# A change to a kernel

A Trainium2 kernel in Tile. Each change is traced through the code before it is run; then its result is given, and at the end why.

## The reference

~~~python
import jax, jax.numpy as jnp
from jax import lax
import numpy as np
D_MODEL = 1024
BATCH = 1
SEQ = 512
DEPTH = 2
SC_WIDTH = D_MODEL // 2
SC_KERNEL = 3
MLA_HEADS = 8
MLA_NOPE = 64
MLA_ROPE = 32
MLA_V = 64
MLA_Q_RANK = 384
MLA_KV_RANK = 256
ROPE_BASE = 10000.0
Q_BLOCK = 128
IN_COLS = 3 * SC_WIDTH + MLA_Q_RANK + MLA_KV_RANK + MLA_ROPE
MIX_WIDTH = SC_WIDTH + MLA_HEADS * MLA_V
CONF_KERNEL = 31
CONF_WIDTH = D_MODEL
D_FF = 4 * D_MODEL
N_EVEN = (DEPTH + 1) // 2
N_ODD = DEPTH // 2
EPS = 1e-6
kernel_name = "hybrid_shortconv_mla_conformer_encoder"
def rms_norm(x, g):
    xf = x.astype(jnp.float32)
    y = xf * lax.rsqrt(jnp.mean(xf * xf, axis=-1, keepdims=True) + EPS)
    return (y * g.astype(jnp.float32)).astype(x.dtype)
def layer_norm(x, g, b):
    xf = x.astype(jnp.float32)
    mu = jnp.mean(xf, axis=-1, keepdims=True)
    var = jnp.mean(jnp.square(xf - mu), axis=-1, keepdims=True)
    y = (xf - mu) * lax.rsqrt(var + EPS)
    return (y * g.astype(jnp.float32) + b.astype(jnp.float32)).astype(x.dtype)
def depthwise_conv(x, w):
    k = w.shape[0]
    return lax.conv_general_dilated(
        x, w[:, None, :].astype(x.dtype), window_strides=(1,),
        padding=[(k // 2, k // 2)], dimension_numbers=('NWC', 'WIO', 'NWC'),
        feature_group_count=x.shape[-1])
def apply_rope(x, cos, sin):
    half = x.shape[-1] // 2
    xf = x.astype(jnp.float32)
    x1, x2 = xf[..., :half], xf[..., half:]
    out = jnp.concatenate([x1 * cos - x2 * sin, x2 * cos + x1 * sin], axis=-1)
    return out.astype(x.dtype)
def block_attention(q, k, v):
    b, s, h, dq = q.shape
    nblk = s // Q_BLOCK
    qb = q.reshape(b, nblk, Q_BLOCK, h, dq).transpose(1, 0, 2, 3, 4)
    kf = k.astype(jnp.float32)
    scale = dq ** -0.5
    def one_block(q_blk):
        sc = jnp.einsum('bqhd,bkhd->bhqk', q_blk.astype(jnp.float32), kf) * scale
        p = jax.nn.softmax(sc, axis=-1)
        return jnp.einsum('bhqk,bkhd->bqhd', p.astype(v.dtype), v)
    o = lax.map(one_block, qb)
    return o.transpose(1, 0, 2, 3, 4).reshape(b, s, h * v.shape[-1])
def parallel_conv_mla(h, positions, w_in, sc_kernel, q_norm, w_uq, kv_norm, w_ukv, w_out):
    b, s, _ = h.shape
    proj = h @ w_in
    cuts = [SC_WIDTH, 2 * SC_WIDTH, 3 * SC_WIDTH,
            3 * SC_WIDTH + MLA_Q_RANK, 3 * SC_WIDTH + MLA_Q_RANK + MLA_KV_RANK]
    gate_b, gate_c, xs, q_lat, kv_lat, k_rope = jnp.split(proj, cuts, axis=-1)
    y_a = gate_b * depthwise_conv(gate_c * xs, sc_kernel)
    q = (rms_norm(q_lat, q_norm) @ w_uq).reshape(b, s, MLA_HEADS, MLA_NOPE + MLA_ROPE)
    q_nope, q_pe = q[..., :MLA_NOPE], q[..., MLA_NOPE:]
    kv = (rms_norm(kv_lat, kv_norm) @ w_ukv).reshape(b, s, MLA_HEADS, MLA_NOPE + MLA_V)
    k_nope, v = kv[..., :MLA_NOPE], kv[..., MLA_NOPE:]
    half = MLA_ROPE // 2
    inv_freq = 1.0 / (ROPE_BASE ** (jnp.arange(half, dtype=jnp.float32) / half))
    ang = positions.astype(jnp.float32)[..., None] * inv_freq
    cos, sin = jnp.cos(ang), jnp.sin(ang)
    q_pe = apply_rope(q_pe, cos[:, :, None, :], sin[:, :, None, :])
    k_pe = apply_rope(k_rope, cos, sin)[:, :, None, :]
    q_full = jnp.concatenate([q_nope, q_pe], axis=-1)
    k_full = jnp.concatenate(
        [k_nope, jnp.broadcast_to(k_pe, (b, s, MLA_HEADS, MLA_ROPE))], axis=-1)
    y_b = block_attention(q_full, k_full, v)
    return jnp.concatenate([y_a, y_b], axis=-1) @ w_out
def conformer_conv(h, w_pw1, b_pw1, w_dw, b_dw, ln_g, ln_b, w_pw2, b_pw2):
    u = h @ w_pw1 + b_pw1
    a, g = jnp.split(u, 2, axis=-1)
    u = a * jax.nn.sigmoid(g)
    u = depthwise_conv(u, w_dw) + b_dw
    u = jax.nn.silu(layer_norm(u, ln_g, ln_b))
    return u @ w_pw2 + b_pw2
def squared_relu_mlp(h, w1, w2):
    return jnp.square(jax.nn.relu(h @ w1)) @ w2
def setup_inputs(seed: int = 0) -> dict:
    key = jax.random.key(seed)
    ks = jax.random.split(key, 24)
    def nrm(k, shape, fan_in):
        return jax.random.normal(k, shape, jnp.float32) * (fan_in ** -0.5)
    def gain(k, shape):
        return 1.0 + 0.05 * jax.random.normal(k, shape, jnp.float32)
    def bias(k, shape):
        return 0.02 * jax.random.normal(k, shape, jnp.float32)
    x = jax.random.normal(ks[0], (BATCH, SEQ, D_MODEL), jnp.float32)
    offsets = jax.random.randint(ks[1], (BATCH, 1), 0, SEQ, dtype=jnp.int32)
    positions = jnp.arange(SEQ, dtype=jnp.int32)[None, :] + offsets
    return {
        "x": x,
        "positions": positions,
        "sandwich_gains": gain(ks[2], (DEPTH, 4, D_MODEL)),
        "even_w_in": nrm(ks[3], (N_EVEN, D_MODEL, IN_COLS), D_MODEL),
        "even_sc_kernel": nrm(ks[4], (N_EVEN, SC_KERNEL, SC_WIDTH), SC_KERNEL),
        "even_q_norm": gain(ks[5], (N_EVEN, MLA_Q_RANK)),
        "even_w_uq": nrm(ks[6], (N_EVEN, MLA_Q_RANK, MLA_HEADS * (MLA_NOPE + MLA_ROPE)), MLA_Q_RANK),
        "even_kv_norm": gain(ks[7], (N_EVEN, MLA_KV_RANK)),
        "even_w_ukv": nrm(ks[8], (N_EVEN, MLA_KV_RANK, MLA_HEADS * (MLA_NOPE + MLA_V)), MLA_KV_RANK),
        "even_w_out": nrm(ks[9], (N_EVEN, MIX_WIDTH, D_MODEL), MIX_WIDTH),
        "odd_w_pw1": nrm(ks[10], (N_ODD, D_MODEL, 2 * CONF_WIDTH), D_MODEL),
        "odd_b_pw1": bias(ks[11], (N_ODD, 2 * CONF_WIDTH)),
        "odd_w_dw": nrm(ks[12], (N_ODD, CONF_KERNEL, CONF_WIDTH), CONF_KERNEL),
        "odd_b_dw": bias(ks[13], (N_ODD, CONF_WIDTH)),
        "odd_ln_g": gain(ks[14], (N_ODD, CONF_WIDTH)),
        "odd_ln_b": bias(ks[15], (N_ODD, CONF_WIDTH)),
        "odd_w_pw2": nrm(ks[16], (N_ODD, CONF_WIDTH, D_MODEL), CONF_WIDTH),
        "odd_b_pw2": bias(ks[17], (N_ODD, D_MODEL)),
        "mlp_w1": nrm(ks[18], (DEPTH, D_MODEL, D_FF), D_MODEL),
        "mlp_w2": nrm(ks[19], (DEPTH, D_FF, D_MODEL), D_FF),
    }
def reference(x, positions, sandwich_gains, even_w_in, even_sc_kernel, even_q_norm,
              even_w_uq, even_kv_norm, even_w_ukv, even_w_out, odd_w_pw1, odd_b_pw1,
              odd_w_dw, odd_b_dw, odd_ln_g, odd_ln_b, odd_w_pw2, odd_b_pw2,
              mlp_w1, mlp_w2):
    for i in range(DEPTH):
        g = sandwich_gains[i]
        j = i // 2
        h = rms_norm(x, g[0])
        if i % 2 == 0:
            m = parallel_conv_mla(h, positions, even_w_in[j], even_sc_kernel[j],
                                  even_q_norm[j], even_w_uq[j], even_kv_norm[j],
                                  even_w_ukv[j], even_w_out[j])
        else:
            m = conformer_conv(h, odd_w_pw1[j], odd_b_pw1[j], odd_w_dw[j], odd_b_dw[j],
                               odd_ln_g[j], odd_ln_b[j], odd_w_pw2[j], odd_b_pw2[j])
        x = x + rms_norm(m, g[1])
        h = rms_norm(x, g[2])
        x = x + rms_norm(squared_relu_mlp(h, mlp_w1[i], mlp_w2[i]), g[3])
    return x
_drawn_inputs = setup_inputs
def setup_inputs(seed=0):
    import zlib
    import numpy as np
    out = dict(_drawn_inputs(seed))
    spreads = {}
    factors = {'even_q_norm': 8.0,
     'even_kv_norm': 8.0,
     'odd_b_pw1': 5.112,
     'odd_b_dw': 2.779,
     'odd_ln_b': 5.453,
     'odd_b_pw2': 3.38}
    for name, (base, spread) in spreads.items():
        noise = np.random.default_rng([zlib.crc32(name.encode()), seed]).standard_normal(out[name].shape)
        drawn = base * np.exp(spread * noise) if base else spread * noise
        out[name] = __import__('jax').numpy.asarray(drawn.astype(out[name].dtype))
    for name, factor in factors.items():
        out[name] = (out[name] * factor).astype(out[name].dtype)
    return out
~~~

## The kernel

This version passes the check below. Parts that the changes do not touch are left out, as marked.

~~~python
from contextlib import ExitStack
import numpy as np
import concourse.bass as bass
import concourse.tile as tile
from concourse import mybir
from concourse._compat import with_exitstack
F32 = mybir.dt.float32
F32R = mybir.dt.float32r
I32 = mybir.dt.int32
AF = mybir.ActivationFunctionType
ALU = mybir.AluOpType
AX = mybir.AxisListType
P = 128
T = 512
D = 1024
NC = D // P
NB = T // P
H = 8
NOPE = 64
ROPE = 32
EPS = 1e-6
SCALE = float((NOPE + ROPE) ** -0.5)
CK = 31
HALO = CK // 2
UW = T + 2 * HALO + 2
# ... lines 26 to 33 stand in the diff
TWO_PI = 2.0 * np.pi
C1 = 6.28125
C2 = float(np.float32(np.round((TWO_PI - C1) * 2.0**21) / 2.0**21))
C3 = float(np.float32(TWO_PI - C1 - C2))
PI_DOWN = 3.1415925
V_GAIN = 0
V_QN = V_GAIN + 64
V_KVN = V_QN + 3
V_SC = V_KVN + 2
V_BPW1 = V_SC + 12
V_BDW = V_BPW1 + 16
V_LNG = V_BDW + 8
V_LNB = V_LNG + 8
V_BPW2 = V_LNB + 8
V_DW = V_BPW2 + 8
NV = V_DW + 8 * CK
K_ID = 0
K_SEL = 128
K_ONE = 256
K_FREQ = 257
K_HALF = 258
K_A = 259
K_B = 260
K_C = 261
NK = 262
class Seg:
# ... lines 60 to 72 stand in the diff
    def __getitem__(self, s):
        return self.t[:, s.start - self.lo : s.stop - self.lo]
@with_exitstack
def trunk(ctx: ExitStack, tc: tile.TileContext, a, out: bass.AP):
    nc = tc.nc
    cp = ctx.enter_context(tc.tile_pool(name="cp", bufs=1))
    wp = ctx.enter_context(tc.tile_pool(name="wp", bufs=1))
    ap = ctx.enter_context(tc.tile_pool(name="ap", bufs=1))
    sp = ctx.enter_context(tc.tile_pool(name="sp", bufs=1))
    pp = ctx.enter_context(tc.tile_pool(name="pp", bufs=1, space=bass.MemoryType.PSUM))
    uid = [0]
    scope = {}
    def new(pool, tag, bufs, w=T, dt=F32):
        uid[0] += 1
# ... lines 87 to 97 stand in the diff
        return new(pp, tag, BANKS[tag])
    def accum():
        scope["turn"] += 1
        return ps(scope["acc"][scope["turn"] % len(scope["acc"])])
    def misc():
        return ps("mi")
# ... lines 104 to 116 stand in the diff
    sel = kst[:, K_SEL : K_SEL + P]
    one = kst[:, K_ONE : K_ONE + 1]
    def col(i, n=1):
# ... lines 120 to 131 stand in the diff
        hi = new(pool, pre + "hi", bufs, STRIP, F32R)[:, :n]
# ... lines 133 to 144 stand in the diff
                out=lo, in0=src, scalar=scale, in1=hi.bitcast(F32), op0=ALU.mult, op1=ALU.subtract
            )
    def mm(acc, terms):
        n = len(terms)
        for i, ((sh, sl), (mh, ml)) in enumerate(terms):
# ... lines 150 to 173 stand in the diff
                self.parts.append(t)
# ... lines 175 to 189 stand in the diff
                    nc.tensor.matmul(
                        s[:bw, b : b + 1],
                        q[:, b * bw : (b + 1) * bw],
                        one,
                        start=i == 0,
                        stop=i == len(self.parts) - 1,
                    )
# ... lines 197 to 202 stand in the diff
        )
        nc.vector.tensor_scalar(
            out=r.bitcast(I32), in0=v.bitcast(I32), scalar1=-0.5, scalar2=float(0x5F3759DF),
            op0=ALU.mult, op1=ALU.add,
        )
        for _ in range(3):
            nc.vector.scalar_tensor_tensor(
                out=q, in0=r, scalar=-0.5, in1=r, op0=ALU.mult, op1=ALU.mult
            )
            nc.vector.tensor_tensor(out=q, in0=q, in1=v, op=ALU.mult)
# ... lines 213 to 218 stand in the diff
        for b, sl in seg.blocks():
            nc.tensor.matmul(
                o[:, sl],
                r[:, b : b + 1].to_broadcast([bw, P]),
                ident[:bw, :bw],
                start=True,
                stop=True,
            )
        return o[:, seg.sl]
# ... lines 228 to 252 stand in the diff
    G = 4
    def w1_strip(layer, g, m, **kw):
        return strip(a["w1"][layer, g * NC + m], **kw)
# ... lines 256 to 281 stand in the diff
                for seg in HALVES:
                    for m in range(NC):
                        up(ws[m], hs, hid[m], seg)
            else:
                for m in range(NC):
                    up(w1_strip(layer, g, m), hs, hid[m], FULL)
# ... lines 288 to 299 stand in the diff
        ycat=("ycat", 4 * NB, T), sqf=("ycat", 4 * NB, T), acc1f=("ycat", 4 * NB, T),
        pt=("pt", 4, 2 * T), pr=("pr", 4, T + 2), tq=("tq", 1, T),
    )
    warm = small(1)
    nc.vector.memset(warm, 0.0)
    nc.scalar.activation(warm, warm, AF.Copy)
    nc.sync.dma_start(vec[:, :V_QN], a["vecs"][:, :V_QN])
    xs = [Win(xt()) for _ in range(NC)]
# ... lines 308 to 314 stand in the diff
        for j in chunks:
            split_x(j)
    nc.sync.dma_start(kst, a["consts"])
    nc.sync.dma_start(vec[:, V_QN:], a["vecs"][:, V_QN:])
# ... lines 319 to 324 stand in the diff
    nc.vector.tensor_copy(ang, posi)
    nc.vector.tensor_scalar(
        out=ang, in0=ang, scalar1=kst[:, K_FREQ : K_FREQ + 1], scalar2=None, op0=ALU.mult
    )
    nc.vector.tensor_scalar(
        out=kk, in0=ang, scalar1=float(1.0 / TWO_PI), scalar2=MAGIC, op0=ALU.mult, op1=ALU.add
    )
    nc.vector.tensor_scalar(out=kk, in0=kk, scalar1=-MAGIC, scalar2=None, op0=ALU.add)
    for c in (C1, C2, C3):
        nc.vector.scalar_tensor_tensor(
            out=ang, in0=kk, scalar=-c, in1=ang, op0=ALU.mult, op1=ALU.add
# ... lines 336 to 339 left out
    nc.scalar.activation(kk, ang, AF.Sin, scale=kst[:, K_HALF : K_HALF + 1])
    nc.vector.tensor_scalar(
# ... lines 342 to 345 left out
        op0=ALU.mult,
        op1=ALU.add,
    )
    nc.vector.tensor_tensor(out=z, in0=z, in1=kk, op=ALU.mult)
    nc.vector.tensor_scalar(
        out=z, in0=z, scalar1=kst[:, K_C : K_C + 1], scalar2=None, op0=ALU.add
    )
    def spread_sb(r):
        t = xt()
        nc.scalar.activation(t, spread(r), AF.Copy)
        return t
    R0 = spread_sb(rstd(s0.done(), D))
    def latent(m0, n, gain, slot):
        lat, ss = [], Sum(n, FULL)
        for j in range(n):
            acc = linear(win[m0 + j] if m0 + j < len(win) else strip(a["win"][m0 + j]), hs)
# ... lines 362 to 367 stand in the diff
        return lat, rstd(ss.done(), n * P)
    ql, rq_c = latent(0, 3, V_QN, lambda: Win(new(ap, "x", NC, dt=F32R)))
    kvl, rkv_c = latent(3, 2, V_KVN, lambda: Win(mt(F32R)))
    acc = linear(strip(a["win"][5]), hs)
    tk, zr = tmp("ycat"), tmp("ycat")
    nc.vector.tensor_tensor(out=zr, in0=z, in1=R0, op=ALU.mult)
    nc.vector.tensor_tensor(out=tk, in0=acc, in1=zr, op=ALU.mult)
    kpe = misc()
    nc.tensor.matmul(kpe, sel, tk, start=True, stop=True)
    K = [(mt(F32R), mt(F32R)), (mt(F32R), mt(F32R))]
    for par in range(2):
        pr = slice(64 - 64 * par, 128 - 64 * par)
        split((K[par][0][pr, :], K[par][1][pr, :]), kpe[pr, :], nc.vector)
    def ypair():
        return Win(tmp("ycat", F32R)), Win(tmp("ycat", F32R))
    ya = []
    for i in range(4):
        accc = linear(strip(a["win"][6 + 3 * i]), hs)
        tcg = tmp("pr")[:, :T]
        nc.vector.tensor_tensor(out=tcg, in0=accc, in1=R0, op=ALU.mult)
        accx = linear(strip(a["win"][7 + 3 * i]), hs)
        cx = tmp("pr")
        nc.gpsimd.memset(cx[:, 0:1], 0.0)
        nc.gpsimd.memset(cx[:, T + 1 : T + 2], 0.0)
        tx = tmp("tq")
        nc.vector.tensor_tensor(out=tx, in0=accx, in1=R0, op=ALU.mult)
        nc.gpsimd.tensor_tensor(out=cx[:, 1 : T + 1], in0=tx, in1=tcg, op=ALU.mult)
        v = tmp("pr")[:, :T]
        nc.vector.tensor_scalar(
            out=v, in0=cx[:, 0:T], scalar1=col(V_SC + i * 3), scalar2=None, op0=ALU.mult
        )
        for k in (1, 2):
            nc.vector.scalar_tensor_tensor(
                out=v,
                in0=cx[:, k : k + T],
                scalar=col(V_SC + i * 3 + k),
                in1=v,
                op0=ALU.mult,
                op1=ALU.add,
            )
        accb = linear(strip(a["win"][8 + 3 * i]), hs)
        tb = tmp("pr")[:, :T]
        nc.vector.tensor_tensor(out=tb, in0=accb, in1=R0, op=ALU.mult)
        nc.gpsimd.tensor_tensor(out=v, in0=v, in1=tb, op=ALU.mult)
        h = ypair()
        split((h[0].t, h[1].t), v, nc.gpsimd)
        ya.append(h)
    rq = spread(rq_c)
    TE, TO = ht(), ht()
    nc.scalar.activation(TE[0:64, :], rq[0:64, :], AF.Copy)
    nc.scalar.activation(TO[64:128, :], rq[64:128, :], AF.Copy)
# ... lines 419 to 424 left out
        acc = ps("S")
# ... lines 426 to 440 left out
    for p in range(H // 2):
        acc = linear(strip(a["wk"][p]), kvl, acc=ps("pj"))
# ... lines 443 to 445 left out
        for par in range(2):
# ... lines 447 to 451 left out
            tq = tmp("tq")
            nc.vector.tensor_tensor(out=tq, in0=acc, in1=(TE, TO)[par], op=ALU.mult)
            split(Q, tq, nc.vector if h == 0 else nc.gpsimd)
            for seg in HALVES:
                PT = [tmp("pt", F32R).rearrange("p (k q) -> p k q", k=NB) for _ in range(2)]
                for b in range(seg.lo // P, seg.hi // P):
                    S = ps("S")
                    mm(S, [(tuple(t[:, b * P : (b + 1) * P] for t in Q), Kh)])
                    mx, sm = small(1), small(1)
                    nc.vector.reduce_max(out=mx, in_=S, axis=AX.X)
                    nc.vector.tensor_scalar(
                        out=mx, in0=mx, scalar1=-SCALE, scalar2=None, op0=ALU.mult
                    )
                    pr_ = tmp("pr")[:, :T]
                    nc.scalar.activation(pr_, S, AF.Exp, bias=mx, scale=SCALE, accum_out=sm)
                    nc.vector.reciprocal(sm, sm)
                    nc.vector.tensor_scalar(
                        out=pr_, in0=pr_, scalar1=sm, scalar2=None, op0=ALU.mult
                    )
                    tp = misc()
                    for kb in range(NB):
                        nc.tensor.transpose(
                            tp[:, kb * P : (kb + 1) * P], pr_[:, kb * P : (kb + 1) * P], ident
                        )
                    o = b * P - seg.lo
                    dst = tuple(t[:, :, o : o + P] for t in PT)
                    split(dst, tp.rearrange("p (k q) -> p k q", k=NB), nc.vector)
                o = ps("o")[:, seg.sl]
                mm(
                    o,
                    [
                        (
                            tuple(t[:, p * P : (p + 1) * P] for t in V[kb]),
                            tuple(t[:, kb, :] for t in PT),
# ... lines 486 to 489 left out
                split((yt[0].t[nr, seg.sl], yt[1].t[nr, seg.sl]), o[nr, :], nc.vector)
        yb.append(yt)
    ycat = ya + yb
    ws = [strip(a["wout"][m]) for m in range(NC)]
    ms = [Win(mt()) for _ in range(NC)]
    xs = [Win(xt()) for _ in range(NC)]
    for j in range(NC):
        load_x(xs[j], j)
    hs = [hpair() for _ in range(NC)]
    for seg in HALVES:
        ssum = Sum(NC, seg)
        for m in range(NC):
# ... lines 502 to 527 stand in the diff
            nc.gpsimd.memset(u[:, 0:HALO], 0.0)
            nc.gpsimd.memset(u[:, HALO + T : UW], 0.0)
        nc.vector.scalar_tensor_tensor(
            out=u[:, HALO + seg.lo : HALO + seg.hi],
            in0=acca,
            scalar=col(V_BPW1 + c),
            in1=tg,
# ... lines 535 to 652 stand in the diff
    return np.ascontiguousarray(
        w.reshape(k // P, P, m // P, P).transpose(2, 1, 0, 3).reshape(m // P, P, k)
    )
def _cols(v):
    return np.ascontiguousarray(v.reshape(-1, P).T)
def _consts():
    half = ROPE // 2
    inv = (1.0 / np.power(np.float32(10000.0), np.arange(half, dtype=np.float32) / half)).astype(np.float32)
    k = np.zeros((P, NK), np.float32)
    k[:, K_ID : K_ID + P] = np.eye(P)
    for m in range(P):
# ... lines 664 to 667 left out
    for p in range(P):
        j, s = p % 32, (p // 32) % 2
        k[p, K_FREQ] = inv[j % half]
        if s == 0:
            k[p, K_HALF], k[p, K_A], k[p, K_B], k[p, K_C] = 0.5, -2.0, 0.0, 1.0
        else:
            k[p, K_HALF], k[p, K_A], k[p, K_B], k[p, K_C] = 1.0, 0.0, (-1.0 if j < half else 1.0), 0.0
    return k
def _pack(i):
    i = {n: np.asarray(v) for n, v in i.items()}
    half = ROPE // 2
    swap = np.r_[half:ROPE, 0:half]
# ... lines 680 to 684 left out
    parts = [lat, kr2, kr2]
    for n in range(4):
        s = slice(n * P, (n + 1) * P)
        parts += [c[:, s], x[:, s], b[:, s]]
# ... lines 689 to 695 left out
    wk = np.ascontiguousarray(ukv[:, :, :NOPE].reshape(256, 512))
    wv = ukv[:, :, NOPE:].reshape(2, P, 512).transpose(1, 0, 2).reshape(P, 1024)
    dw = i["odd_w_dw"][0]
    vecs = [
# ... lines 700 to 702 left out
        i["even_sc_kernel"][0].reshape(3, 4, P).transpose(2, 1, 0).reshape(P, 12),
# ... lines 704 to 708 left out
        dw.reshape(CK, NC, P).transpose(2, 1, 0).reshape(P, NC * CK),
    ]
    w2 = i["mlp_w2"].reshape(2, 4, D, D)
    return {
        "xT": np.ascontiguousarray(i["x"][0].T),
# ... lines 714 to 716 left out
        "win": _blocks(np.concatenate(parts, axis=1)),
        "wq": _blocks(np.concatenate(heads, axis=1)),
        "wk": _blocks(wk),
        "wv": np.ascontiguousarray(wv),
        "wout": _blocks(i["even_w_out"][0]),
        "pw1": _blocks(i["odd_w_pw1"][0]),
        "pw2": _blocks(i["odd_w_pw2"][0]),
        "w1": np.stack([_blocks(i["mlp_w1"][n]) for n in range(2)]),
        "w2": np.stack([np.stack([_blocks(w2[n, g]) for g in range(4)]) for n in range(2)]),
    }
def kernel(**inputs):
    import concourse.bacc as bacc
    from concourse.bass_utils import run_bass_kernel_spmd
    nc = bacc.Bacc("TRN2", target_bir_lowering=False, num_devices=1)
    arrays, args = {}, {}
    for name, v in _pack(inputs).items():
        arrays[f"in_{name}"] = v
        args[name] = nc.dram_tensor(
# ... lines 735 to 741 stand in the diff
~~~

## The check

Each version is built for the chip and then run in the instruction-level simulator with its race detector on. The run must end, and the outputs must be finite and agree with the reference within bounds. A version can fail by a data race, a semaphore race, a deadlock, NaN or inf, wrong values, a read of memory that it has not written, or a refusal by the build. The simulator fills memory that was never written with NaN and refuses most reads of bytes that still belong to an earlier tile. Tile gives a tile its slot at its first write; tiles of one tag take their slots in the order in which the code first writes them, while other ready work may be reordered; a deadlock over slots is found when the kernel is built.

## Change 1, to the kernel above

~~~diff
--- before.py
+++ after.py
@@ -26,8 +26,23 @@
 STRIP = 1024
 N_W = 8
 N_RAW = 2
-CONV = [("pe", 0, 31), ("v", 1, 0, 240, 3), ("v", 2, 0, 240, 3), ("v", 1, 240, 512, 3), ("v", 2, 240, 512, 3), ("out", 0), ("pe", 3, 31), ("v", 4, 0, 512, 6), ("v", 5, 0, 512, 6), ("out", 3), ("pe", 7, 10), ("v", 6, 0, 256, 6), ("out", 7), ("v", 7, 0, 256, 4)]
-CONV_B = [("v", 6, 256, 512, 6), ("v", 7, 256, 512, 4)]
+FIRST = 1
+NEXT = 3
+PROGRAM = [('up', 'A', 0, 1), ('down', 'A', 0, 1), ('up', 'A', 0, 2), ('down', 'A', 0, 2), ('up', 'A', 0, 3), ('down', 'A', 0, 3), ('join0', 'A'), ('up', 'B', 0, 1), ('pw1', 'A', 0, 8), ('down', 'B', 0, 1), ('up', 'B', 0, 2), ('down', 'B', 0, 2), ('up', 'B', 0, 3), ('norm', 'A'), ('down', 'B', 0, 3), ('join0', 'B'), ('pw2', 'A'), ('pw1', 'B', 0, 3), ('join', 'A'), ('pw1', 'B', 3, 8), ('up', 'A', 1, 0), ('down', 'A', 1, 0), ('up', 'A', 1, 1), ('down', 'A', 1, 1), ('up', 'A', 1, 2), ('norm', 'B'), ('pw2', 'B'), ('join', 'B'), ('down', 'A', 1, 2), ('up', 'B', 1, 0), ('down', 'B', 1, 0), ('up', 'B', 1, 1), ('down', 'B', 1, 1), ('up', 'B', 1, 2), ('down', 'B', 1, 2)]
+LO = {('up', 'A', 0, 1): (2, 1), ('down', 'A', 0, 1): (2, 1), ('up', 'A', 0, 2): (2, 1), ('down', 'A', 0, 2): (2, 1), ('up', 'A', 0, 3): (2, 1), ('down', 'A', 0, 3): (2, 1)}
+CONV_A = [(0, 0)] * 8
+CONV_B = [(0, 0)] * 8
+TAP_US = 0.4
+GAP = 0.8
+PULL = (0, 1, 2, 0, 1)
+PULL_N = (0, 2, 1)
+FILL = {"up": 2.2, "down": 2.2, "first": 2.5, "sum": 1.9, "pw1": 4.7, "pw2": 2.2}
+DIAG_ACT = True
+AHEAD = 3
+RAW0 = 8
+MINW = 256
+HW = 272
+PAD = 16
 CHAIN = {"sq": 3, "acc1": 2, "t": 2, "t2": 2}
 BANKS = {"S": 3, "pj": 2, "o": 1, "mi": 2}
 MAGIC = 12582912.0
@@ -60,13 +75,15 @@
     def __init__(self, lo, hi, bw):
         self.lo, self.hi, self.bw = lo, hi, bw
         self.w, self.nb = hi - lo, (hi - lo) // bw
+        self.n = max(self.w, MINW)
     @property
     def sl(self):
         return slice(self.lo, self.hi)
     def blocks(self):
         return [(b, slice(self.lo + b * self.bw, self.lo + (b + 1) * self.bw)) for b in range(self.nb)]
 FULL = Seg(0, T, P)
-HALVES = (Seg(0, 256, P), Seg(256, T, P))
+HALVES = A, B = Seg(0, 256, P), Seg(256, T, P)
+A1, B1 = Seg(0, 272, 68), Seg(272, T, 120)
 class Win:
     def __init__(self, t, lo=0):
         self.t, self.lo = t, lo
@@ -87,11 +104,11 @@
         return pool.tile([P, w], dt, tag=tag, bufs=bufs, name=f"{tag}{uid[0]}")
     def phase(name, acc, **tags):
         pool = tc.tile_pool(name=name, bufs=1, reuse_waits="tile")
-        scope.update(sb=pool.__enter__(), tags=tags, acc=acc, turn=0, raws=0, sum=nc.vector)
+        scope.update(sb=pool.__enter__(), tags=tags, acc=acc, turn=0, raws=0, los=0, lo=(1, 0), sum=nc.vector, square=nc.vector)
         return pool
     def tmp(kind, dt=F32):
         if kind in CHAIN:
-            return new(ap, kind, CHAIN[kind], 256, dt)
+            return new(ap, kind, CHAIN[kind], HW, dt)
         tag, bufs, w = scope["tags"][kind]
         return new(scope["sb"], tag, bufs, w, dt)
     def ps(tag):
@@ -104,13 +121,13 @@
     def xt():
         return new(ap, "x", NC)
     def ht(dt=F32):
-        return new(ap, "h", 2 * NC, dt=dt)
+        return new(ap, "h", 2 * NC, T + PAD, dt=dt)[:, :T]
     def mt(dt=F32):
         return new(ap, "m", NC, dt=dt)
     def hpair():
-        return Win(ht(F32R)), Win(ht(F32R))
+        return tuple(Win(new(ap, "h", 2 * NC, T + PAD, dt=F32R)) for _ in range(2))
     def small(w=NB):
-        return new(sp, f"s{w}", 16, w)
+        return new(sp, f"s{w}", 8 if w == 1 else 12, w)
     kst = cp.tile([P, NK], F32, name="kst")
     vec = cp.tile([P, NV], F32, name="vec")
     ident = kst[:, K_ID : K_ID + P]
@@ -120,12 +137,12 @@
         return vec[:, i : i + n]
     def load_x(t, j):
         nc.sync.dma_start(t.t, a["xT"][j * P : (j + 1) * P, :])
-    def strip(src, eng=None, pool=None, extra=None):
+    def strip(src, pool=None, extra=None):
         n = src.shape[-1]
         pool, pre, bufs = (wp, "w", N_W) if extra is None else (scope["sb"], "e", extra)
         scope["raws"] += 1
         more = scope["tags"].get("raw")
-        if more and scope["raws"] % (N_RAW + more[1]) < more[1]:
+        if more and scope["raws"] > RAW0 and scope["raws"] % (N_RAW + more[1]) < more[1]:
             raw = tmp("raw")[:, :n]
         else:
             raw = new(wp, "raw", N_RAW, STRIP)[:, :n]
@@ -133,12 +150,18 @@
         lo = new(pool, pre + "lo", bufs, STRIP, F32R)[:, :n]
         nc.sync.dma_start(raw, src)
         nc.scalar.activation(hi, raw, AF.Copy)
-        (eng or nc.gpsimd).tensor_tensor(out=lo, in0=raw, in1=hi.bitcast(F32), op=ALU.subtract)
+        scope["los"] += 1
+        eng = nc.vector if scope["los"] % scope["lo"][0] < scope["lo"][1] else nc.gpsimd
+        eng.tensor_tensor(out=lo, in0=raw, in1=hi.bitcast(F32), op=ALU.subtract)
         return hi, lo
-    def split(dst, src, eng, scale=None):
+    def split(dst, src, eng, scale=None, late=None):
         hi, lo = dst
         nc.scalar.activation(hi, src, AF.Copy, scale=1.0 if scale is None else scale)
-        if scale is None:
+        if late is not None:
+            late.append(
+                lambda: eng.tensor_tensor(out=lo, in0=src, in1=hi.bitcast(F32), op=ALU.subtract)
+            )
+        elif scale is None:
             eng.tensor_tensor(out=lo, in0=src, in1=hi.bitcast(F32), op=ALU.subtract)
         else:
             nc.vector.scalar_tensor_tensor(
@@ -150,24 +173,49 @@
             nc.tensor.matmul(acc, sh, mh, start=i == 0, stop=False)
             nc.tensor.matmul(acc, sh, ml, start=False, stop=False)
             nc.tensor.matmul(acc, sl, mh, start=False, stop=i == n - 1)
-    def linear(w, xs, seg=FULL, acc=None):
-        acc = (accum() if acc is None else acc)[:, seg.sl]
+    def linear(w, xs, seg=FULL, acc=None, back=False, whole=False):
+        lo = seg.hi - seg.n if back else seg.lo
+        cols = slice(lo, lo + seg.n)
+        acc = (accum() if acc is None else acc)[:, : seg.n]
         wh, wl = w
         mm(
             acc,
             [
                 (
                     (wh[:, k * P : k * P + P], wl[:, k * P : k * P + P]),
-                    (x[0][seg.sl], x[1][seg.sl]),
+                    (x[0][cols], x[1][cols]),
                 )
                 for k, x in enumerate(xs)
             ],
         )
-        return acc
+        return acc if whole else acc[:, seg.lo - lo : seg.hi - lo]
+    late, convs, credit, turn = [], [], [0.0], [0]
+    def settle(keep=0):
+        while len(late) > keep:
+            late.pop(0)()
+    def fill(us):
+        if scope.get("pulling"):
+            return
+        credit[0] += us
+        while convs and credit[0] >= TAP_US:
+            credit[0] -= TAP_US
+            turn[0] += 1
+            conv = convs[turn[0] % min(len(convs), 2)]
+            if next(conv, None) is None:
+                convs.remove(conv)
+        if not convs:
+            credit[0] = min(credit[0], 0.0)
+    steps = []
+    def pull(n):
+        scope["pulling"] = True
+        while n and steps and not steps[0][0]:
+            steps.pop(0)[1]()
+            n -= 1
+        scope["pulling"] = False
     class Sum:
         def __init__(self, n, seg, eng=None):
             self.n, self.seg, self.eng = n, seg, eng or scope["sum"]
-            self.parts, self.i, self.own = [], 0, False
+            self.parts, self.i, self.n_sq, self.own = [], 0, 0, False
         def add(self, t, own=False):
             self.i += 1
             if self.i == 1 or self.i == self.n:
@@ -175,15 +223,17 @@
                 self.own = own
             else:
                 acc = self.parts[0]
-                dst = acc if self.own else tmp("acc1" if self.seg.w <= 256 else "acc1f")[:, : self.seg.w]
+                dst = acc if self.own else tmp("acc1" if self.seg.w <= HW else "acc1f")[:, : self.seg.w]
                 self.eng.tensor_tensor(out=dst, in0=acc, in1=t, op=ALU.add)
                 self.parts[0], self.own = dst, True
         def square(self, src):
-            first = self.i == 0 and self.n > 1
-            t = tmp(("acc1" if first else "sq") + ("" if self.seg.w <= 256 else "f"))[:, : self.seg.w]
+            first = self.n_sq == 0 and self.n > 1
+            self.n_sq += 1
+            t = tmp(("acc1" if first else "sq") + ("" if self.seg.w <= HW else "f"))[:, : self.seg.w]
             nc.scalar.activation(t, src, AF.Square)
-            self.add(t, first)
+            late.append(lambda: self.add(t, first))
         def done(self):
+            settle()
             s, bw = misc(), self.seg.bw
             for b in range(self.seg.nb):
                 for i, q in enumerate(self.parts):
@@ -197,6 +247,7 @@
             return s[:bw, : self.seg.nb]
     def rstd(s, d):
         bw, nb = s.shape
+        fill(GAP)
         v, r, q = (small()[:bw, :nb] for _ in range(3))
         nc.vector.tensor_scalar(
             out=v, in0=s, scalar1=1.0 / d, scalar2=EPS, op0=ALU.mult, op1=ALU.add
@@ -213,6 +264,7 @@
             nc.vector.scalar_tensor_tensor(
                 out=r, in0=q, scalar=1.5, in1=r, op0=ALU.add, op1=ALU.mult
             )
+        fill(GAP)
         return r
     def spread(r, seg=FULL):
         o, bw = misc(), seg.bw
@@ -228,25 +280,38 @@
     def gains(layer, n):
         return V_GAIN + (layer * 4 + n) * NC
     def residual(xs, ms, s, gain, seg):
+        pull(PULL[0])
         bc = spread(rstd(s, D), seg)
+        pull(PULL[1])
+        def add(j, t):
+            nc.vector.scalar_tensor_tensor(
+                out=xs[j][seg.sl], in0=t, scalar=col(gain + j), in1=xs[j][seg.sl],
+                op0=ALU.mult, op1=ALU.add,
+            )
         for j in range(NC):
             t = tmp("t")[:, : seg.w]
             nc.vector.tensor_tensor(out=t, in0=ms[j][seg.sl], in1=bc, op=ALU.mult)
-            nc.vector.scalar_tensor_tensor(
-                out=xs[j][seg.sl], in0=t, scalar=col(gain + j), in1=xs[j][seg.sl],
-                op0=ALU.mult, op1=ALU.add,
-            )
+            settle()
+            late.append(lambda j=j, t=t: add(j, t))
+        settle()
     def prenorm(xs, gain, hs, seg):
         s = Sum(NC, seg)
+        pull(PULL[2])
         for j in range(NC):
             s.square(xs[j][seg.sl])
-        bc = spread(rstd(s.done(), D), seg)
+            settle(1)
+        s = s.done()
+        pull(PULL[3])
+        bc = spread(rstd(s, D), seg)
+        pull(PULL[4])
         for j in range(NC):
             t = tmp("t2")[:, : seg.w]
             nc.vector.scalar_tensor_tensor(
                 out=t, in0=xs[j][seg.sl], scalar=col(gain + j), in1=bc, op0=ALU.mult, op1=ALU.mult
             )
-            split((hs[j][0][seg.sl], hs[j][1][seg.sl]), t, nc.vector)
+            settle()
+            split((hs[j][0][seg.sl], hs[j][1][seg.sl]), t, nc.vector, late=late)
+        settle()
     def boundary(layer, n, ssum, seg, ms, hs):
         residual(xs, ms, ssum.done(), gains(layer, n), seg)
         prenorm(xs, gains(layer, 2) if n == 1 else gains(layer + 1, 0), hs, seg)
@@ -256,26 +321,31 @@
     def w2_strip(layer, g, m, **kw):
         return strip(a["w2"][layer, g, m], **kw)
     def up(w, hs, dst, seg):
-        acc = linear(w, hs, seg)
-        y = tmp("y")[:, : seg.w]
+        acc = linear(w, hs, seg, whole=True)
+        cols = slice(seg.lo, seg.lo + seg.n)
+        y = tmp("y")[:, : seg.n]
         nc.scalar.activation(y, acc, AF.Relu)
-        nc.vector.scalar_tensor_tensor(
-            out=y, in0=acc, scalar=0.0, in1=y, op0=ALU.max, op1=ALU.mult
-        )
-        split((dst[0][seg.sl], dst[1][seg.sl]), y, nc.vector)
+        if scope["square"] is nc.scalar:
+            nc.scalar.activation(y, y, AF.Square)
+        else:
+            nc.vector.scalar_tensor_tensor(
+                out=y, in0=acc, scalar=0.0, in1=y, op0=ALU.max, op1=ALU.mult
+            )
+        split((dst[0][cols], dst[1][cols]), y, nc.vector)
     def down(w, hid, m, seg, first, ssum=None):
         acc = linear(w, hid, seg)
         if first:
             nc.scalar.activation(m[seg.sl], acc, AF.Copy)
         else:
             nc.vector.tensor_tensor(out=m[seg.sl], in0=acc, in1=m[seg.sl], op=ALU.add)
+        settle()
         if ssum is not None:
             ssum.square(m[seg.sl])
     MLP = dict(acc=["S", "pj", "S", "pj", "S", "o"], hid=("hid", 2 * NC, T), y=("y", 3, T))
-    def hids():
-        return [(Win(tmp("hid", F32R)), Win(tmp("hid", F32R))) for _ in range(NC)]
-    def mlp(layer, hs, ms, post):
-        for g in range(G):
+    def hids(lo=0):
+        return [(Win(tmp("hid", F32R), lo), Win(tmp("hid", F32R), lo)) for _ in range(NC)]
+    def mlp(layer, groups, hs, ms, post=None):
+        for g in groups:
             hid = hids()
             if g == 0:
                 ws = [w1_strip(layer, g, m) for m in range(NC)]
@@ -288,12 +358,19 @@
             if g < G - 1:
                 for m in range(NC):
                     down(w2_strip(layer, g, m), hid, ms[m], FULL, g == 0)
-        ws = [w2_strip(layer, G - 1, m, extra=2 if m < 2 else None) for m in range(NC)]
-        for seg in HALVES:
-            ssum = Sum(NC, seg)
-            for m in range(NC):
-                down(ws[m], hid, ms[m], seg, False, ssum)
-            post(ssum, seg)
+            else:
+                ws = [w2_strip(layer, g, m, extra=2 if m < 2 else None) for m in range(NC)]
+                for seg in HALVES:
+                    ssum = Sum(NC, seg)
+                    for m in range(NC):
+                        down(ws[m], hid, ms[m], seg, False, ssum)
+                    post(ssum, seg)
+    queue, ahead = [], []
+    def take():
+        while queue and len(ahead) <= AHEAD:
+            src, scope["lo"] = queue.pop(0)
+            ahead.append(strip(src))
+        return ahead.pop(0)
     ph = phase(
         "m0",
         acc=["S", "pj", "S", "pj", "S"],
@@ -308,7 +385,7 @@
     hs = [hpair() for _ in range(NC)]
     def split_x(j):
         load_x(xs[j], j)
-        split((hs[j][0].t, hs[j][1].t), xs[j].t, nc.vector, col(gains(0, 0) + j))
+        split((hs[j][0].t[:, :T], hs[j][1].t[:, :T]), xs[j].t, nc.vector, col(gains(0, 0) + j))
     win = []
     for chunks in ((0, 1), (2, 3, 4), (5, 6, 7)):
         win.append(strip(a["win"][len(win)]))
@@ -319,6 +396,7 @@
     s0 = Sum(NC, FULL, nc.vector)
     for j in range(NC):
         s0.square(xs[j].t)
+        settle()
     posi = tmp("ycat", I32)
     nc.scalar.dma_start(posi, a["positions"].to_broadcast([P, T]))
     ang, kk, z = tmp("ycat"), tmp("ycat"), xt()
@@ -362,6 +440,7 @@
             t = tmp("ycat")
             nc.vector.tensor_tensor(out=t, in0=acc, in1=R0, op=ALU.mult)
             ss.square(t)
+            settle()
             h = slot(), slot()
             split((h[0].t, h[1].t), t, nc.vector, col(gain + j))
             lat.append(h)
@@ -502,26 +581,30 @@
             down(ws[m], ycat, ms[m], seg, True, ssum)
         boundary(0, 1, ssum, seg, ms, hs)
     ph.__exit__(None, None, None)
+    tp = ctx.enter_context(tc.tile_pool(name="tp", bufs=1, reuse_waits="tile"))
     ph = phase("m1", **MLP)
-    ms = [Win(mt()) for _ in range(NC)]
-    hs2 = [hpair() for _ in range(NC)]
-    mlp(0, hs, ms, lambda ssum, seg: boundary(0, 3, ssum, seg, ms, hs2))
-    hs = hs2
+    for h in hs:
+        for t in h:
+            nc.scalar.activation(t[T : T + PAD], ident[:, :PAD], AF.Copy, scale=0.0)
+    mlp(0, range(FIRST - 1), hs, ms)
+    taps = vec[:, V_DW : V_DW + NC * CK]
+    taps_hi, taps_lo = tmp("y", F32R)[:, : NC * CK], new(tp, "taps", 1, NC * CK)
+    split((taps_hi, taps_lo), taps, nc.vector)
+    mlp(0, range(FIRST - 1, FIRST), hs, ms)
     ph.__exit__(None, None, None)
     ph = phase(
         "m2",
-        acc=["S"],
-        u=("u", NC, UW), us=("us", 2, UW), sg=("sg", 2, UW), prod=("prod", 4, UW),
-        pacc=("pacc", 2, UW), raw=("raw2", 3, STRIP), dg=("dg", 12, P), wr=("wr", 1, NC * CK),
+        acc=["S", "pj", "S", "pj", "S", "o"],
+        u=("u", NC, UW), prod=("prod", 3, 256), us=("us", 2, 256 + 2 * HALO), dg=("dg", 12, P),
+        hid=("hid", 2 * NC, HW), y=("y", 3, HW), sg=("y", 3, HW),
+        raw=("raw2", 1, STRIP),
     )
-    taps = vec[:, V_DW : V_DW + NC * CK]
-    taps_hi, taps_lo = tmp("wr", F32R), cp.tile([P, NC * CK], F32, name="taps_lo")
-    split((taps_hi, taps_lo), taps, nc.vector)
+    scope["square"] = nc.scalar
     us = [tmp("u") for _ in range(NC)]
     def glu(c, wa, wg, seg):
         u = us[c]
-        acca = linear(wa, hs, seg)
-        accg = linear(wg, hs, seg)
+        acca = linear(wa, hs, seg, back=True)
+        accg = linear(wg, hs, seg, back=True)
         tg = tmp("sg")[:, : seg.w]
         nc.scalar.activation(tg, accg, AF.Sigmoid, bias=col(V_BPW1 + NC + c))
         if seg.lo == 0:
@@ -535,118 +618,161 @@
             op0=ALU.add,
             op1=ALU.mult,
         )
-    ws = [(strip(a["pw1"][c]), strip(a["pw1"][NC + c])) for c in range(4)]
-    for seg in HALVES:
-        for c in range(4):
-            glu(c, *ws[c], seg)
-    for c in range(4, NC):
-        glu(c, strip(a["pw1"][c]), strip(a["pw1"][NC + c]), FULL)
-    def conv_pe(c, n):
-        cv = ps("o")
-        uh, ul = tmp("us", F32R), tmp("us", F32R)
-        split((uh, ul), us[c], nc.vector)
-        terms = []
-        for k in range(n):
-            i = c * CK + k
-            dh, dl = tmp("dg", F32R), tmp("dg", F32R)
-            nc.scalar.activation(dh, ident, AF.Copy, scale=col(V_DW + i))
+    vs, todo, normed = [m.t for m in ms], [], []
+    def convolve(c, seg, n_pe, n_pool):
+        acc = vs[c][:, seg.sl]
+        def tap(k):
+            return us[c][:, seg.lo + k : seg.hi + k], col(V_DW + c * CK + k)
+        if n_pe:
+            w = seg.w + 2 * HALO
+            uh, ul = tmp("us", F32R)[:, :w], tmp("us", F32R)[:, :w]
+            split((uh, ul), us[c][:, seg.lo : seg.lo + w], nc.vector)
+            terms = []
+            for k in range(n_pe):
+                i = c * CK + k
+                dh, dl = tmp("dg", F32R), tmp("dg", F32R)
+                nc.scalar.activation(dh, ident, AF.Copy, scale=col(V_DW + i))
+                diag_lo(dl, taps_lo[:, i : i + 1])
+                terms.append(((dh, dl), (uh[:, k : k + seg.w], ul[:, k : k + seg.w])))
+            cv = accum()[:, : seg.w]
+            mm(cv, terms)
+            nc.scalar.activation(acc, cv, AF.Identity, bias=col(V_BDW + c))
+        else:
+            src, wk = tap(0)
+            nc.scalar.activation(acc, src, AF.Identity, scale=wk, bias=col(V_BDW + c))
+        k0 = max(n_pe, 1)
+        for k in range(k0, k0 + n_pool):
+            src, wk = tap(k)
+            t = tmp("prod")[:, : seg.w]
+            nc.scalar.activation(t, src, AF.Copy, scale=wk)
+            nc.gpsimd.tensor_tensor(out=acc, in0=acc, in1=t, op=ALU.add)
+        def steps():
+            for k in range(k0 + n_pool, CK):
+                src, wk = tap(k)
+                nc.vector.scalar_tensor_tensor(
+                    out=acc, in0=src, scalar=wk, in1=acc, op0=ALU.mult, op1=ALU.add
+                )
+                yield k
+        convs.append(steps())
+    def diag_lo(dl, t):
+        if DIAG_ACT:
+            nc.scalar.activation(dl, ident, AF.Copy, scale=t)
+        else:
             nc.gpsimd.tensor_scalar(
-                out=dl, in0=ident, scalar1=taps_lo[:, i : i + 1], scalar2=0.0,
-                op0=ALU.mult, op1=ALU.add,
-            )
-            terms.append(((dh, dl), (uh[:, k : k + T], ul[:, k : k + T])))
-        mm(cv, terms)
-        return cv, n
-    def conv_out(c, cv, n):
-        acc = vs[c] if n == CK else tmp("pacc")[:, :T]
-        nc.scalar.activation(acc, cv, AF.Identity, bias=col(V_BDW + c))
-        return acc, n
-    def conv(c, lo, hi, n_pool, acc=None, k0=0):
-        def tap(k):
-            return us[c][:, lo + k : hi + k], col(V_DW + c * CK + k)
-        cv = ps("pj")[:, : hi - lo]
-        if acc is not None:
-            acc = acc[:, lo:hi]
-        ks = list(range(k0, CK))
-        for k in ks[:n_pool]:
-            src, wk = tap(k)
-            if acc is None:
-                acc = tmp("pacc")[:, : hi - lo]
-                nc.scalar.activation(acc, src, AF.Identity, scale=wk, bias=col(V_BDW + c))
-            else:
-                t = tmp("prod")[:, : hi - lo]
-                nc.scalar.activation(t, src, AF.Copy, scale=wk)
-                nc.gpsimd.tensor_tensor(out=acc, in0=acc, in1=t, op=ALU.add)
-        for i, k in enumerate(ks[n_pool:]):
-            src, wk = tap(k)
-            if i == 0:
-                nc.vector.tensor_scalar(out=cv, in0=src, scalar1=wk, scalar2=None, op0=ALU.mult)
-            else:
-                nc.vector.scalar_tensor_tensor(
-                    out=cv, in0=src, scalar=wk, in1=cv, op0=ALU.mult, op1=ALU.add
-                )
-        nc.vector.tensor_tensor(out=vs[c][:, lo:hi], in0=cv, in1=acc, op=ALU.add)
-    vs = [mt() for _ in range(NC)]
-    on_pe = {}
-    def convolve(steps):
-        for step, c, *args in steps:
-            if step == "pe":
-                on_pe[c] = conv_pe(c, *args)
-            elif step == "out":
-                on_pe[c] = conv_out(c, *on_pe[c])
-            else:
-                conv(c, *args, *on_pe.get(c, ()))
-    ms = [Win(tmp(kind)[:, :T]) for kind in ["us", "us", "sg", "sg"] + ["prod"] * 4]
-    hs2 = [hpair() for _ in range(NC)]
-    ws = [strip(a["pw2"][m]) for m in range(NC)]
-    def layer_norm(seg, slot):
-        sl = []
+                out=dl, in0=ident, scalar1=t, scalar2=0.0, op0=ALU.mult, op1=ALU.add
+            )
+    def layer_norm(seg):
         vsum = Sum(NC, seg, nc.gpsimd)
         for c in range(NC):
             vsum.add(vs[c][:, seg.sl])
         mu = small()[: seg.bw, : seg.nb]
+        fill(GAP)
         nc.vector.tensor_scalar(
             out=mu, in0=vsum.done(), scalar1=1.0 / D, scalar2=None, op0=ALU.mult
         )
         mub = spread(mu, seg)
+        fill(GAP)
+        pull(PULL_N[0])
         s2 = Sum(NC, seg)
         for c in range(NC):
             v = vs[c][:, seg.sl]
             nc.vector.tensor_tensor(out=v, in0=v, in1=mub, op=ALU.subtract)
+            settle()
             s2.square(v)
-        rb = spread(rstd(s2.done(), D), seg)
+        s2 = s2.done()
+        pull(PULL_N[1])
+        rb = spread(rstd(s2, D), seg)
+        pull(PULL_N[2])
         for c in range(NC):
             v = vs[c][:, seg.sl]
             nc.vector.tensor_tensor(out=v, in0=v, in1=rb, op=ALU.mult)
+            settle(1)
             nc.scalar.activation(v, v, AF.Silu, bias=col(V_LNB + c), scale=col(V_LNG + c))
-            t = slot()
-            sl.append((Win(t[:, 0 : seg.w], seg.lo), Win(t[:, seg.w : 2 * seg.w], seg.lo)))
-            split((sl[c][0][seg.sl], sl[c][1][seg.sl]), v, nc.vector)
-        return sl
-    def pw2(seg, sl):
-        ssum = Sum(NC, seg)
-        for m in range(NC):
-            acc = linear(ws[m], sl, seg)
-            nc.scalar.activation(ms[m][seg.sl], acc, AF.Identity, bias=col(V_BPW2 + m))
-            ssum.square(ms[m][seg.sl])
-        return ssum
-    A, B = HALVES
-    convolve(CONV)
-    sl_a = layer_norm(A, lambda: ht(F32R))
-    convolve(CONV_B)
-    scope["acc"] = ["S", "pj", "S", "pj", "S", "o"]
-    sum_a = pw2(A, sl_a)
-    sl_b = layer_norm(B, lambda: tmp("u", F32R))
-    boundary(1, 1, sum_a, A, ms, hs2)
-    boundary(1, 1, pw2(B, sl_b), B, ms, hs2)
+            split((hs[c][0][seg.sl], hs[c][1][seg.sl]), v, nc.vector, late=late)
+        settle()
+    def start(c, seg):
+        if (CONV_A if seg is A1 else CONV_B)[c][0]:
+            return
+        if seg is A1:
+            convolve(c, A, *CONV_A[c])
+        else:
+            todo.append((c, B, *CONV_B[c]))
+            if normed:
+                convolve(*todo.pop(0))
+    half0, half1 = {"A": A1, "B": B1}, {"A": A, "B": B}
+    hid, sums = {}, {}
+    def up_step(h, layer, g, m):
+        seg = (half1 if layer else half0)[h]
+        if m == 0:
+            hid[h] = hids(seg.lo)
+        up(take(), hs, hid[h][m], seg)
+        fill(FILL["up"])
+    def down_step(h, layer, g, m):
+        seg = (half1 if layer else half0)[h]
+        last = layer == 0 and g == G - 1
+        if last and m == 0:
+            sums[h] = Sum(NC, seg)
+        down(take(), hid[h], ms[m], seg, g == 0, sums[h] if last else None)
+        fill(FILL["sum" if last else "down" if g else "first"])
+    def pw1_step(h, c):
+        glu(c, take(), take(), half0[h])
+        start(c, half0[h])
+        fill(FILL["pw1"])
+    def pw2_step(h, m):
+        seg = half1[h]
+        if m == 0:
+            sums[h] = Sum(NC, seg)
+        acc = linear(take(), hs, seg)
+        nc.scalar.activation(ms[m][seg.sl], acc, AF.Identity, bias=col(V_BPW2 + m))
+        settle()
+        sums[h].square(ms[m][seg.sl])
+        fill(FILL["pw2"])
+    def norm_step(h):
+        while convs:
+            fill(1.0)
+        if h == "A":
+            normed.append(h)
+            while todo:
+                convolve(*todo.pop(0))
+        layer_norm(half1[h])
+    for what, h, *args in PROGRAM:
+        lo = LO.get((what, h, *args), (1, 0))
+        def add(fn, *fargs, chain=False):
+            steps.append((chain, lambda: fn(*fargs)))
+        if what == "up":
+            queue.extend((a["w1"][args[0], args[1] * NC + m], lo) for m in range(NC))
+            for m in range(NC):
+                add(up_step, h, *args, m)
+        elif what == "down":
+            queue.extend((a["w2"][args[0], args[1], m], lo) for m in range(NC))
+            for m in range(NC):
+                add(down_step, h, *args, m)
+        elif what == "pw1":
+            queue.extend((a["pw1"][i], lo) for c in range(*args) for i in (c, NC + c))
+            for c in range(*args):
+                add(pw1_step, h, c)
+        elif what == "conv":
+            add(lambda h, c: convolve(c, half1[h], *(CONV_A if h == "A" else CONV_B)[c]), h, *args)
+        elif what == "norm":
+            add(norm_step, h, chain=True)
+        elif what == "pw2":
+            queue.extend((a["pw2"][m], lo) for m in range(NC))
+            for m in range(NC):
+                add(pw2_step, h, m)
+        elif what == "join0":
+            add(lambda h: boundary(0, 3, sums[h], half0[h], ms, hs), h, chain=True)
+        elif what == "join":
+            add(lambda h: boundary(1, 1, sums[h], half1[h], ms, hs), h, chain=True)
+    with tc.manual_schedule(engines={mybir.EngineType.DVE}):
+        while steps:
+            steps.pop(0)[1]()
     ph.__exit__(None, None, None)
     ph = phase("m3", **MLP)
-    ms2 = [Win(mt()) for _ in range(NC)]
     def finish(ssum, seg):
-        residual(xs, ms2, ssum.done(), gains(1, 3), seg)
+        residual(xs, ms, ssum.done(), gains(1, 3), seg)
         for j in range(NC):
             nc.sync.dma_start(out[j * P : (j + 1) * P, seg.sl], xs[j][seg.sl])
-    mlp(1, hs2, ms2, finish)
+    mlp(1, range(NEXT, G), hs, ms, finish)
     ph.__exit__(None, None, None)
 def _blocks(w):
     k, m = w.shape
@@ -735,7 +861,7 @@
             f"in_{name}", v.shape, mybir.dt.from_np(v.dtype), kind="ExternalInput"
         ).ap()
     out = nc.dram_tensor("out_0", (D, T), F32, kind="ExternalOutput").ap()
-    with tile.TileContext(nc) as tc:
+    with tile.TileContext(nc, schedule_with_timeline_sim=True) as tc:
         trunk(tc, args, out)
     r = run_bass_kernel_spmd(nc, [arrays], core_ids=[0])
     return np.ascontiguousarray(r.results[0]["out_0"].T)[None]
~~~

### Trace

**Step 1. Hunks in order.**
- Constants: `PROGRAM`, `CONV_A/B` all `(0, 0)`, `PULL`, `PULL_N`, `HW = 272`, `PAD = 16`.
- `Seg` gains `n`; `A1` is 0..272 in blocks of 68 and `B1` is 272..512 in blocks of 120.
- Tags: chain tiles become 272 wide, `h` tiles 528 wide, and `small` has 8 or 12 slots.
- `strip` picks its engine from `scope["lo"]`; `split` and `Sum.square` may defer DVE work into `late`.
- `linear` gains `back` and `whole`. `fill`, `pull` and `steps` are new.
- `residual` and `prenorm` contain pulls, and `up` may square on ACT.
- `mlp` takes groups; `take` prefetches strips.
- Phase m2 is rewritten. `vs` are now the `ms` tiles and the normalised output goes into `hs`.
- Phase m3 runs only group 3. DVE is manually scheduled.

**Step 2. Are the padding columns written before they are read?** `up` on B1 uses `cols = slice(272, 528)` and so reads h columns 512..528. After m0, `nc.scalar.activation(t[T : T + PAD], ident[:, :PAD], AF.Copy, scale=0.0)` writes them for every pair. The destination hid has `lo=272`, giving local 0..256 of 272. `down` reads the same 256 and keeps 240. `split_x` slices `[:, :T]`. The suspicion ends with the zero-fill line.

**Step 3. Block shapes.** For A1, `done` multiplies four 68-column pieces into `s[:68, 0:4]`; for B1 it makes two of 120 into `s[:120, 0:2]`. Each column's group is opened and closed before the next opens, so clearing bits over the bank harms none. `spread` writes `o[:, sl]` within 512 fp32, one bank.

**Step 4. Halo.** Conv A reads `us[c][:, k : 256+k]` with k up to 30, so columns up to 285. `glu` on A1 writes 15..286 and memsets 0..14 and 527..543. Conv B reads 256..541, covered by B1's 287..526 and the right halo. `glu` on B1 with `back=True` reads h columns 256..511; 256..271 come from `join0 A`, and `norm A` writes only 0..255. All are written.

**Step 5. Space.** The fixed part in m0 is:
- wp 73728, x 16384, h 16·2112 = 33792, m 16384
- chains 9·1088 = 9792, kst 1056, vec 1536, small 20·32 = 640

Together that is 153312. The m0 tags are ycat 32768, pt 16384, pr 4·2080 = 8320 and tq 2048, in all 59520. The sum is 212832 against about 208 KiB, so it fits only narrowly on the printed tags. In m2, with taps 992, the phase takes about 53.7 KB, or about 208000. In m3 it takes 55296, giving 209600. Both fit.

**Step 6. Deferred sums.** `square` writes its tile on ACT and appends the add. `acc1` has two slots. During `join0 B`, pulled `pw2 A` opens one sum and prenorm opens another, which makes two live. `sq` has three slots and callers settle before or just after. Each `done` starts with `settle()`. No slot cycle is visible.

**Step 7. Strip order.** `take` pops `ahead` in queue order. Steps leave `steps` from the front only, pulled or not, and no chain step takes a strip. At most four strips are ahead of eight slots. Weights match their steps.

**Step 8. What does each chain step pull?** `pull` runs `while n and steps and not steps[0][0]`, so it takes whatever stands next unless `chain` is True. Only norm and the joins are added with `chain=True`. For each:
- `join0 A` pulls (0,1,2,0,1) = four steps of `up B 0 1`. They read h from 272 up, while the join writes 0..271. Independent.
- `norm A` pulls 0+2+1 steps of `down B 0 3`, which touch ms 272..511. Independent of vs 0..255.
- `join0 B` pulls four steps of `pw2 A`. They read h 0..255, complete after `norm A`, and write ms 0..255. Independent.
- `join A` pulls `pw1 B` from c=3. These read h 256..511, while the join writes 0..255. Their convs write vs 256..511, and join0 A and join0 B have already read ms there. Independent.
- `join B` pulls `down A 1 2`. Independent.
- `norm B` is followed in `PROGRAM` by `('pw2', 'B')`.

**Step 9. Does anything hold pw2 B behind norm B?** Its steps are added by `add(pw2_step, h, m)`, so chain is False. In `layer_norm(B)`, after `s2 = s2.done()`, comes `pull(PULL_N[1])` with 2, which runs `pw2_step("B", 0)` and `("B", 1)`. After `rb = spread(...)`, `pull(PULL_N[2])` with 1 runs m=2. The loop that writes `split((hs[c][0][seg.sl], hs[c][1][seg.sl]), v, ...)` comes only after both.

Those three therefore execute `linear(take(), hs, seg)` on h columns 256..511 as they stand. These hold the rms-normed block input left by `join0 B`, not the SiLU of the layer norm. The bytes are written and belong to the same tile, so no uninitialised read and no foreign-tile read arises. Program order gives Tile a definite write-after-read order, so no race arises either.

**Step 10. The aliasing adds a second error.** `vs = [m.t for m in ms]`. The pulled step writes `nc.scalar.activation(ms[m][seg.sl], acc, AF.Identity, ...)` on 256..511, which is `vs[m][:, seg.sl]` for m=0,1,2. The following loop then multiplies these by `rb`, applies SiLU in place and splits them into `hs`. Three of eight conv channels are lost, so m=3..7 are computed from wrong inputs. For m=0..2, ms ends as a SiLU output, while the sum of squares was taken from the earlier contents.

**Step 11. Size and finiteness.** Inputs are finite, and the statistics stay positive. `join B` adds the rms-normalised m to xs for tokens 256..511, so the error has the order of the branch itself, then enters layer 1's MLP. Half the tokens change by order one.

**Step 12. Remaining places.** m3 runs group 3 with the full `hs`, and groups 0..2 of layer 1 appear for both halves. GpSimd operands are in SBUF only. ACT writes y and squares it in place, both in SBUF. What `manual_schedule` does with DVE order beyond program order is not printed.

**Step 13. Weighing.** The pull of `pw2 B` inside `norm B` is fixed by Python order and occurs on every schedule. The close m0 space sum and an unseen DVE slot cycle are only possible. The forecast is finite but wrong output for tokens 256..511.

Verdict before the run: it gives wrong values (chance of passing: 4 in 100).

### Result

The version gave wrong values.

~~~text
output 0 (1, 512, 1024): relative error 4.531e-01 (under 2e-2 is asked for); farthest at (0, 502, 348): 12.776006698608398 for 2.859163522720337
~~~

## Trying a fix

Steps 9 and 10 found it: the pulled `pw2 B` steps 0 to 2 read `hs` too early and overwrite `vs`. The farthest token, 502, lies in 256..511; 4.531e-01 exceeds 2e-2. `norm B` needs independent work behind it, as `norm A` has: `up A 1 2` fits.

~~~diff
--- before.py
+++ after.py
@@ -29,5 +29,5 @@
 FIRST = 1
 NEXT = 3
-PROGRAM = [('up', 'A', 0, 1), ('down', 'A', 0, 1), ('up', 'A', 0, 2), ('down', 'A', 0, 2), ('up', 'A', 0, 3), ('down', 'A', 0, 3), ('join0', 'A'), ('up', 'B', 0, 1), ('pw1', 'A', 0, 8), ('down', 'B', 0, 1), ('up', 'B', 0, 2), ('down', 'B', 0, 2), ('up', 'B', 0, 3), ('norm', 'A'), ('down', 'B', 0, 3), ('join0', 'B'), ('pw2', 'A'), ('pw1', 'B', 0, 3), ('join', 'A'), ('pw1', 'B', 3, 8), ('up', 'A', 1, 0), ('down', 'A', 1, 0), ('up', 'A', 1, 1), ('down', 'A', 1, 1), ('up', 'A', 1, 2), ('norm', 'B'), ('pw2', 'B'), ('join', 'B'), ('down', 'A', 1, 2), ('up', 'B', 1, 0), ('down', 'B', 1, 0), ('up', 'B', 1, 1), ('down', 'B', 1, 1), ('up', 'B', 1, 2), ('down', 'B', 1, 2)]
+PROGRAM = [('up', 'A', 0, 1), ('down', 'A', 0, 1), ('up', 'A', 0, 2), ('down', 'A', 0, 2), ('up', 'A', 0, 3), ('down', 'A', 0, 3), ('join0', 'A'), ('up', 'B', 0, 1), ('pw1', 'A', 0, 8), ('down', 'B', 0, 1), ('up', 'B', 0, 2), ('down', 'B', 0, 2), ('up', 'B', 0, 3), ('norm', 'A'), ('down', 'B', 0, 3), ('join0', 'B'), ('pw2', 'A'), ('pw1', 'B', 0, 3), ('join', 'A'), ('pw1', 'B', 3, 8), ('up', 'A', 1, 0), ('down', 'A', 1, 0), ('up', 'A', 1, 1), ('down', 'A', 1, 1), ('norm', 'B'), ('up', 'A', 1, 2), ('pw2', 'B'), ('join', 'B'), ('down', 'A', 1, 2), ('up', 'B', 1, 0), ('down', 'B', 1, 0), ('up', 'B', 1, 1), ('down', 'B', 1, 1), ('up', 'B', 1, 2), ('down', 'B', 1, 2)]
 LO = {('up', 'A', 0, 1): (2, 1), ('down', 'A', 0, 1): (2, 1), ('up', 'A', 0, 2): (2, 1), ('down', 'A', 0, 2): (2, 1), ('up', 'A', 0, 3): (2, 1), ('down', 'A', 0, 3): (2, 1)}
 CONV_A = [(0, 0)] * 8
~~~

`norm B` now pulls three of the eight `up A 1 2` steps, which read `hs` columns 0..255 and write `hid`, while the norm touches 256..511. The remaining five run before `pw2 B`. Norm steps queue no strips, so weight order stays, and `hid` is allocated in the same order. No tile is added. The moved DVE order could expose a slot cycle, but the pulled work opens no sum, so that risk is small. Chance of passing: 90 in 100.

The patched version passed the check.

The pass confirms that work independent of the norm may stand behind `norm B`; the patched version was not run on a chip. The patch cures the fault and keeps three pulled steps. It gives up running `up A 1 2` ahead of `norm B`, so the `fill` calls of its eight steps no longer advance the convs before the `while convs` loop of `norm B`. `pull` still tests `steps[0][0]` alone, so a dependence check there would also guard later orders.

## Why change 1 failed

The rule comes from the code: a pulled step must neither read what the chain step still being traced has yet to write nor overwrite what that step still uses. Before the change, `layer_norm(B, ...)` returned `sl_b` before `pw2(B, sl_b)` was traced, and `vs` and `ms` were separate tiles. A chip would be harmed too (not run), since the wrong order is in the program that Tile received and synchronises.

The trace in hindsight. The forecast was right. Steps 8 to 10 decided it.

Step 9 is partly false: h columns 256..511 do not all hold what was "left by `join0 B`". B1 starts at 272, so 256..271 came from `join0 A`.

Step 4 is incomplete in its cover for conv B: B1's 287..526 and the right halo leave 256..286, which `glu` on A1 wrote. Its conclusion that all are written stands. Step 10's "eight conv channels" are eight blocks of 128 channels.

Step 5 is false in "the phase takes about 53.7 KB". With every `CONV_A` and `CONV_B` entry `(0, 0)`, `us`, `prod` and `dg` are never allocated. The used tags take 17408 + 17408 + 3264 + 4096 = 42176 bytes, so the total is 196480. The conclusion that it fits stands.

The failing run reached its output comparison, which settles the close space sum in m0 and the slot-cycle doubt for that version; the pass settles both for the patched version.

To carry over. When a change lets one long step pull later steps from a list into its middle, check for each such step that its actual successors neither read what it has yet to write nor overwrite buffers it still uses, aliases included.
